# A change to a kernel

A Trainium2 kernel in Tile. Each change is traced through the code before it is run; then its result is given, and at the end why.

## The inputs

From the reference program:

~~~python
D_MODEL = 1024
BATCH = 1
SEQ = 1024
DEPTH = 1
GRID_W = 64
HEAD_DIM_A = 128
N_Q_HEADS_A = 8
N_KV_HEADS_A = 2
ROPE_THETA = 10000.0
Q_BLOCK = 128
HEAD_DIM_B = 64
N_HEADS_PER_DIL = 4
DIL_PAIRS = ((128, 1), (512, 4), (2048, 16))
N_HEADS_B = N_HEADS_PER_DIL * len(DIL_PAIRS)
BAND_BLOCK = 64
N_REL_BUCKETS = 32
REL_MAX_DIST = 1024
D_FF = 4 * D_MODEL
D_PLE = 256
NORM_EPS = 1e-6
NEG_INF = -1e30
SPLIT_SIZES = (
    N_Q_HEADS_A * HEAD_DIM_A,
    N_KV_HEADS_A * HEAD_DIM_A,
    N_KV_HEADS_A * HEAD_DIM_A,
    N_HEADS_B * HEAD_DIM_B,
    N_HEADS_B * HEAD_DIM_B,
    N_HEADS_B * HEAD_DIM_B,
    D_MODEL,
    D_MODEL,
)
D_IN_PROJ = sum(SPLIT_SIZES)
kernel_name = "hybrid_gqa_axialrope_dilated_swa_sqrelu_ple"
_drawn_inputs = setup_inputs
def setup_inputs(seed: int = 0) -> dict:
    key = jax.random.key(seed)
    ks = jax.random.split(key, 20)
    f32 = jnp.float32
    def w(k, shape, fan_in):
        return jax.random.normal(k, shape, f32) * (fan_in ** -0.5)
    def gain(k, shape):
        return 1.0 + 0.05 * jax.random.normal(k, shape, f32)
    return {
        "x": jax.random.normal(ks[0], (BATCH, SEQ, D_MODEL), f32),
        "p": jax.random.normal(ks[1], (DEPTH, BATCH, SEQ, D_PLE), f32),
        "norm_mix_g": gain(ks[2], (DEPTH, D_MODEL)),
        "w_in": w(ks[3], (DEPTH, D_MODEL, D_IN_PROJ), D_MODEL),
        "b_gate": 0.02 * jax.random.normal(ks[4], (DEPTH, 2 * D_MODEL), f32),
        "q_norm_g": gain(ks[5], (DEPTH, HEAD_DIM_A)),
        "k_norm_g": gain(ks[6], (DEPTH, HEAD_DIM_A)),
        "rel_bias": 0.5 * jax.random.normal(ks[7], (N_REL_BUCKETS, N_HEADS_B), f32),
        "w_out_a": w(ks[8], (DEPTH, N_Q_HEADS_A * HEAD_DIM_A, D_MODEL), N_Q_HEADS_A * HEAD_DIM_A),
        "w_out_b": w(ks[9], (DEPTH, N_HEADS_PER_DIL * HEAD_DIM_B, D_MODEL), N_HEADS_PER_DIL * HEAD_DIM_B),
        "w_out": w(ks[10], (DEPTH, D_MODEL, D_MODEL), D_MODEL),
        "norm_mlp_g": gain(ks[11], (DEPTH, D_MODEL)),
        "w_ff1": w(ks[12], (DEPTH, D_MODEL, D_FF), D_MODEL),
        "w_ff2": w(ks[13], (DEPTH, D_FF, D_MODEL), D_FF),
        "norm_ple_g": gain(ks[14], (DEPTH, D_MODEL)),
        "w_ple_gate": w(ks[15], (DEPTH, D_MODEL, D_MODEL), D_MODEL),
        "w_ple": w(ks[16], (DEPTH, D_PLE, D_MODEL), D_PLE),
        "final_norm_g": gain(ks[17], (D_MODEL,)),
    }
def setup_inputs(seed=0):
    import zlib
    import numpy as np
    out = dict(_drawn_inputs(seed))
    spreads = {}
    factors = {'norm_mix_g': 8.0,
     'b_gate': 8.0,
     'q_norm_g': 8.0,
     'k_norm_g': 8.0,
     'norm_ple_g': 200.0,
     'norm_mlp_g': 6.028,
     'p': 3.615,
     'w_ple_gate': 5.135,
     'w_ple': 3.623}
    for name, (base, spread) in spreads.items():
        noise = np.random.default_rng([zlib.crc32(name.encode()), seed]).standard_normal(out[name].shape)
        drawn = base * np.exp(spread * noise) if base else spread * noise
        out[name] = __import__('jax').numpy.asarray(drawn.astype(out[name].dtype))
    for name, factor in factors.items():
        out[name] = (out[name] * factor).astype(out[name].dtype)
    return out
~~~

## The kernel

This version passes the check below. Parts that the changes do not touch are left out, as marked.

~~~python
import math
from contextlib import ExitStack
import numpy as np
import concourse.bass as bass
import concourse.tile as tile
from concourse import mybir
from concourse.masks import make_identity
F32 = mybir.dt.float32
F32R = mybir.dt.float32r
I32 = mybir.dt.int32
AF = mybir.ActivationFunctionType
ALU = mybir.AluOpType
AX = mybir.AxisListType
P = 128
S = 1024
D = 1024
NT = S // P
KD = D // P
GRID_W = 64
HA, HKV, DA = 8, 2, 128
DB = 64
HG = 4
DILS = (1, 4, 16)
BW = 64
FF = 4096
DPLE = 256
EPS = 1e-6
BIG = 1e30
ROPE_THETA = 10000.0
N_REL_BUCKETS = 32
REL_MAX_DIST = 1024
C_QA, C_KA, C_VA = 0, 1024, 1280
C_QB, C_KB, C_VB = 1536, 2304, 3072
C_GA = 3840
NOFF = 512
N_WT = 10
N_GW = 7
def _bucket(rel):
    nb = N_REL_BUCKETS // 2
# ... lines 40 to 64 left out
class Ring:
    def __init__(self, slots):
        self.slots, self.i = list(slots), 0
    def next(self):
        s = self.slots[self.i % len(self.slots)]
        self.i += 1
        return s
class Region:
    def __init__(self, tc, name, dtype, side, space=None):
        kw = {"space": space} if space is not None else {"side": side}
        self.pool = tc.alloc_tile_pool(name=name, bufs=1, **kw)
        self.name, self.dtype, self.n = name, dtype, 0
    def take(self, n):
        self.n += 1
        t = self.pool.tile([P, n], self.dtype, name=f"{self.name}{self.n}")
        return t[:, :]
    def ring(self, k, n):
        return Ring([self.take(n) for _ in range(k)])
    def close(self):
        self.pool.release()
def v3(ap, k):
    return ap.rearrange("p (k c) -> p k c", k=k)
class Winograd:
    SIDE = {1: "a11", 2: "a12", 3: "s4", 4: "a22", 5: "s1", 6: "s2", 7: "s3"}
    def __init__(self, layer, units, ps, outs, sums, operand, a22_units=1):
        self.l, self.nc, self.a22_units = layer, layer.nc, a22_units
        self.units, self.ps, self.outs, self.sums, self.operand = units, ps, outs, sums, operand
    def half(self, n):
        if n == 512:
            x = [self.units.next() for _ in range(self.a22_units)][0]
            return v3(x[:, :512], 4), v3(x[:, 512:], 4)
        return tuple(v3(self.units.next(), 8) for _ in range(2))
    @staticmethod
    def cut(x, i):
        return tuple(a[:, 4 * i:4 * i + 4, :] for a in x)
    def two(self, x, y):
        o = self.half(1024)
        for i, src in enumerate((x, y)):
            self.l.split(*self.cut(o, i), src)
        return self.cut(o, 0), self.cut(o, 1)
    def early(self, j, w):
        raw = v3(self.l.raw2.next(), KD)
# ... lines 107 to 118 left out
    def late(self, raw, s, o):
        o["s3"], o["s4"] = self.two(s[2], s[3])
        o["a22"] = self.half(512)
        self.l.split(*o["a22"], raw[:, 4:8, P:2 * P])
        return o
    def prod(self, a, b):
        ps = self.ps.next()
        for k in range(4):
            self.l.mm3([ps], (a[0][:, k, :], a[1][:, k, :]), [(b[0][:, k, :], b[1][:, k, :])], k == 0, k == 3)
        return ps
    def pair(self, j, ops, finish, dil=1):
        return Pair(self, j, ops, finish, dil)
    def run(self, jobs, cur=None):
        jobs = list(jobs)
        for i, (j, w, finish, dil) in enumerate(jobs):
            if cur is None:
                cur = self.early(j, w)
            p = self.pair(j, cur[2], finish, dil)
            if i == 0:
                self.late(*cur)
            p.mm(1, 2)
            cur = self.early(*jobs[i + 1][:2]) if i + 1 < len(jobs) else None
            p.mm(6, 5)
            p.first()
            if cur:
                self.late(*cur)
            p.mm(7, 3, 4)
            p.second()
class Pair:
    def __init__(self, wino, j, ops, finish, dil):
        self.w, self.nc, self.j, self.o, self.p, self.finish, self.dil = wino, wino.nc, j, ops, {}, finish, dil
        self.u = [wino.outs.next() for _ in range(2)]
        n = S // dil // 2
        self.c = [u.rearrange("p (c l) -> p l c", c=dil)[:, n * h:n * h + n, :] for u in self.u for h in range(2)]
    def mm(self, *which):
        for i in which:
            ps = self.w.prod(self.o[Winograd.SIDE[i]], self.w.operand[i])
            self.p[i] = ps.rearrange("p (l c) -> p l c", c=self.dil)
    def add(self, out, a, i, op=ALU.add):
        self.nc.vector.tensor_tensor(out=self.c[out], in0=self.c[a], in1=self.p[i], op=op)
    def first(self):
        self.nc.scalar.activation(self.c[0], self.p[1], AF.Copy)
        self.add(1, 0, 6)
        self.add(0, 0, 2)
        self.add(3, 1, 5)
    def second(self):
        self.add(2, 1, 7)
        self.add(1, 3, 3)
        self.add(3, 3, 7)
        self.add(2, 2, 4, ALU.subtract)
        for i in (0, 1):
            self.finish(self.j, i, self.u[i])
class Layer:
    def __init__(self, tc, io, scratch):
        self.tc, self.nc, self.io, self.dr = tc, tc.nc, io, scratch
    def load(self, out, in_):
        self.nc.sync.dma_start(out, in_)
    def split(self, hi, lo, src, eng=None):
        self.nc.scalar.activation(hi, src, AF.Copy)
        (eng or self.nc.vector).tensor_tensor(out=lo, in0=src, in1=hi.bitcast(F32), op=ALU.subtract)
    def mm(self, out, lhsT, rhs, start, stop):
        self.nc.tensor.matmul(out, lhsT=lhsT, rhs=rhs, start=start, stop=stop)
    def mm3(self, outs, lhs, rhss, start, stop):
        for i, o in enumerate(outs):
            self.mm(o, lhs[0], rhss[i][0], start, False)
        for i, o in enumerate(outs):
            self.mm(o, lhs[0], rhss[i][1], False, False)
        for i, o in enumerate(outs):
            self.mm(o, lhs[1], rhss[i][0], False, stop)
    def rsqrt(self, y, x, t):
        v = self.nc.vector
        v.tensor_scalar(y.bitcast(I32), x.bitcast(I32), 1, None, op0=ALU.logical_shift_right)
        v.tensor_scalar(y.bitcast(I32), y.bitcast(I32), -1, 0x5F3759DF, op0=ALU.mult, op1=ALU.add)
        for _ in range(3):
            v.tensor_tensor(out=t, in0=y, in1=y, op=ALU.mult)
            v.scalar_tensor_tensor(t, t, -0.5, x, op0=ALU.mult, op1=ALU.mult)
            v.scalar_tensor_tensor(y, t, 1.5, y, op0=ALU.add, op1=ALU.mult)
    def row_rstd(self, x, junk):
        sm = self.small.next()
        ss, xe, y, t = (sm[:, i:i + 1] for i in range(4))
        self.nc.scalar.activation(junk, x, AF.Square, accum_out=ss)
        self.nc.vector.tensor_scalar(xe, ss, 1.0 / D, EPS, op0=ALU.mult, op1=ALU.add)
        self.rsqrt(y, xe, t)
        return y
    def norm_tile(self, x, gain, xs, ps, hi, lo, junk=None):
        nc = self.nc
        r = self.row_rstd(x, xs if junk is None else junk)
        nc.vector.scalar_tensor_tensor(xs, x, r, gain, op0=ALU.mult, op1=ALU.mult)
        for k in range(KD):
            nc.tensor.transpose(ps[:, k * P:(k + 1) * P], xs[:, k * P:(k + 1) * P], self.ident)
        self.split(hi, lo, v3(ps, KD))
    def gain_row(self, out, g):
        self.load(out, bass.AP(tensor=g.tensor, offset=g.offset, ap=[[0, P], [1, g.shape[0]]]))
    def w_chunk(self, w, c0, ring, kd=KD, cols=P):
        raw = v3(self.raw.next(), kd)
        self.load(raw, w[:, c0:c0 + cols].rearrange("(k p) c -> p k c", p=P))
        hi, lo = v3(ring.next(), kd), v3(ring.next(), kd)
        self.split(hi, lo, raw)
        return hi, lo
    def w_rows(self, w, r0, c0, cols, ring, eng=None):
        n = 1024 // cols
        raw = v3(self.raw.next(), n)
        self.load(raw, w[r0 * P:(r0 + n) * P, c0:c0 + cols].rearrange("(k p) c -> p k c", p=P))
        hi, lo = v3(ring.next(), n), v3(ring.next(), n)
        self.split(hi, lo, raw, eng)
        return [(hi[:, i, :], lo[:, i, :]) for i in range(n)]
    def proj_T(self, ps, w, act):
        for k in range(KD):
            self.mm3([ps[:, 0:512], ps[:, 512:1024]], (w[0][:, k, :], w[1][:, k, :]),
                     [(act[0][:, k, h * 512:(h + 1) * 512], act[1][:, k, h * 512:(h + 1) * 512])
                      for h in range(2)], k == 0, k == KD - 1)
    def run(self):
        tc, nc, io = self.tc, self.nc, self.io
        base = Region(tc, "base", F32, "left")
        self.ident = base.take(128)
        make_identity(nc, self.ident)
        self.small = base.ring(8, 16)
        self.bg = base.take(16)
        self.rq = base.take(64)
        self.qss = base.take(64)
        self.qtmp = base.take(64)
        raw = base.take(4096)
        self.raw = Ring([raw[:, 1024 * i:1024 * i + 1024] for i in range(4)])
        self.raw2 = Ring([raw[:, 2048 * i:2048 * i + 2048] for i in range(2)])
        self.gain = base.ring(1, 1024)
        self.g_ring = Ring([base.take(1024), self.gain.slots[0]])
        pad = Region(tc, "pad", F32, "right")
        pad.take(8)
        psum = Region(tc, "psum", F32, None, space=bass.MemoryType.PSUM)
        self.psum = psum.take(4096)
        self.bank = [self.psum[:, i * 512:(i + 1) * 512] for i in range(8)]
        self.bank2 = [self.psum[:, i * 1024:(i + 1) * 1024] for i in range(4)]
        self.mix_inputs()
        self.attend_a()
        self.mix_outputs()
        self.wg, self.rg = [], []
        self.up()
        self.down()
        self.ple()
        pad.close()
        psum.close()
        base.close()
    def mix_inputs(self):
        tc, nc, io = self.tc, self.nc, self.io
        rh = Region(tc, "rh", F32R, "right")
        hT = [v3(rh.take(8192), KD) for _ in range(2)]
        wt = rh.ring(N_WT, 1024)
        w_in = io["w_in"][0]
        ps_v, ps_t = Ring(self.bank[:4]), Ring(self.bank2[2:])
        fw = Region(tc, "fw", F32, "left")
        fx = fw.take(5 * 1024)
        slots = [fx[:, 1024 * i:1024 * i + 1024] for i in range(5)]
        x_ring = Ring(slots + [self.g_ring.slots[0]])
        vst = Ring([self.raw.slots[i][:, o:o + 512] for i in (2, 3) for o in (0, 512)])
        ht = Region(tc, "ht", F32R, "left")
        t14, t32 = (tuple(v3(ht.take(4096), KD) for _ in range(2)) for _ in range(2))
        wv = Region(tc, "wv", F32R, "left")
        gm = self.gain.next()
        w_ring = Ring(wt.slots + [wv.take(1024) for _ in range(2)])
        wa, wb = [], []
        def weights_a(i):
            wa.extend(self.w_rows(w_in, 2 * i, C_VB, 512, w_ring))
        def weights_b(i):
            wb.extend(self.w_rows(w_in, 4 * i, C_VB + 512, 256, w_ring))
        def v_mm(y, w):
            ps = ps_v.next()[:, :512 if w is wa else 256]
            sl = slice(y * P, (y + 1) * P)
            for k in range(KD):
                self.mm3([ps], (hT[0][:, k, sl], hT[1][:, k, sl]), [w[k]], k == 0, k == KD - 1)
            return ps, y, w
        def v_out(ps, y, w):
            sl = slice(y * P, (y + 1) * P)
            n = 512 if w is wa else 256
            st = vst.next()[:, :n]
            nc.scalar.activation(st, ps, AF.Copy)
            vb = self.dr["vb"]
            if w is wa:
                self.load(vb[0:2, sl, :].rearrange("g p e -> p g e"), v3(st, 2))
            else:
                self.load(vb[2, sl, :], st)
        def values(y, w):
            v_out(*v_mm(y, w))
        def gate_out(c, i, u):
            c = 2 * c + i
            nc.scalar.activation(u, u, AF.Identity, bias=self.bg[:, c:c + 1])
            self.load(self.dr["gd"][c], u)
        def q_out(g, i, u):
            nc.scalar.activation(u, u, AF.Copy, scale=-DB ** -0.5)
            self.load(self.dr["qb"][g, i], u)
        def k_out(g, i, u):
            self.load(self.dr["kb"][g, i], u)
        jobs = []
        for g in range(3):
            for c0, fin in ((C_QB, q_out), (C_KB, k_out)):
                jobs.append((g, w_in[:, c0 + 256 * g:c0 + 256 * g + 256], fin, DILS[g]))
        jobs += [(j, w_in[:, C_GA + 256 * j:C_GA + 256 * j + 256], gate_out, 1) for j in range(N_GW)]
        xs, rs = {}, {}
        def fetch(t):
            xs[t] = x_ring.next()
            self.load(xs[t], io["x"][0, t * P:(t + 1) * P, :])
# ... lines 319 to 328 left out
        def norm(t):
            sl = slice(t * P, (t + 1) * P)
            ps, x = ps_t.next(), xs[t]
            nc.vector.scalar_tensor_tensor(x, x, rs[t], gm, op0=ALU.mult, op1=ALU.mult)
            for k in range(KD):
                nc.tensor.transpose(ps[:, k * P:(k + 1) * P], x[:, k * P:(k + 1) * P], self.ident)
            self.split(hT[0][:, :, sl], hT[1][:, :, sl], v3(ps, KD))
            nc.scalar.activation(x, ps, AF.Copy)
# ... lines 337 to 387 left out
        last = v_mm(7, wa), v_mm(7, wb)
        def part(x, k, c):
            return tuple(a[:, 4 * k:4 * k + 4, 512 * c:512 * c + 512] for a in x)
        own = [slots[4]]
# ... lines 392 to 434 left out
        def gates():
            for c in range(2 * N_GW, 2 * KD):
                for h in range(2):
                    yield from gate_half(c, h)
        def operands(g, pair):
            qT, kT, vv = q_ring.next(), k_ring.next(), v_ring.next()
            self.load_qk(g, pair, qT, kT)
            if g == 0 and pair == 0:
                self.bias_tables(bias)
            self.load_v(g, pair, vv)
            return qT, kT, v3(vv, 9)
# ... lines 446 to 448 left out
        with tc.manual_schedule(engines={mybir.EngineType.PE}):
# ... lines 450 to 476 left out
        fa = Region(tc, "fa", F32, "left")
# ... lines 478 to 489 left out
        rh.close()
    def bias_rows(self, tmp, st, ps):
        nc, io = self.nc, self.io
        hot = v3(tmp[0:64, :3 * NOFF], 3)
# ... lines 494 to 513 left out
        def toeplitz(out, g, e0, n_p, n_k):
            v = vec[g]
            self.load(out, bass.AP(tensor=v.tensor, offset=v.offset + e0,
                                   ap=[[NOFF - 1, n_p], [P * NOFF, HG], [1, n_k]]))
# ... lines 518 to 524 left out
    def load_qk(self, g, pair, qT, kT):
        o = BW if g == 0 else 0
        if g == 0:
            self.nc.gpsimd.memset(kT[:, 0:BW], 0.0)
            self.nc.gpsimd.memset(kT[:, BW + S:BW + S + BW], 0.0)
        self.load(qT, self.dr["qb"][g, pair])
        self.load(kT[:, o:o + S], self.dr["kb"][g, pair])
    def load_v(self, g, pair, vv):
        nc = self.nc
        src = self.dr["vb"][g][:, pair * P:(pair + 1) * P]
# ... lines 535 to 549 left out
    def tiles_b(self, g, m):
        if g == 2:
            return [(i, i * P, i) for i in range(4 * m, 4 * m + 4)]
        return [(i, i * P, i) if g == 0 else (i, 256 * m, 2 * m) for i in (2 * m, 2 * m + 1)]
# ... lines 554 to 558 left out
        ps = self.ps_sc.next()
        for j, (i, w0, _) in enumerate(tiles):
# ... lines 561 to 565 left out
        for j, (i, _, _) in enumerate(tiles):
# ... lines 567 to 597 left out
        for j, (_, _, vt) in enumerate(tiles):
# ... lines 599 to 622 left out
    def weights_b(self, mix):
# ... lines 624 to 630 left out
        mx, z, tt = (mix[:, 288 + 32 * i:320 + 32 * i].rearrange("p (t h) -> p t h", t=NT) for i in range(3))
# ... lines 632 to 645 left out
        rows = mix[0:96, 384:512]
        nc.vector.tensor_copy(rows, pw)
        self.load(self.dr["wd"].rearrange("g h (t p) -> (g h t) p", p=P), rows)
    def merge_b(self, ring):
        v, wd = self.nc.vector, self.dr["wd"]
        for pair in range(2):
# ... lines 652 to 666 left out
        nc, io = self.nc, self.io
# ... lines 668 to 670 left out
        for part in range(2):
            self.load(other.rearrange("p (h i d) -> p h i d", h=2, i=2)[:, :, part, :],
                      bass.AP(tensor=g.tensor, offset=g.offset + 32 * (1 - part), ap=[[0, P], [64, 2], [1, 32]]))
        for tab, src, gg in ((tabs[0], "rope_cos", own), (tabs[1], "rope_sin", other)):
# ... lines 675 to 681 left out
        for part in range(2):
# ... lines 683 to 690 left out
        ps_a, ps_t = Ring(self.bank[4:]), Ring(self.bank[2:4] + self.bank[:1])
# ... lines 692 to 735 left out
    def attend_a(self):
# ... lines 737 to 743 left out
        p_ring = Ring([f.take(1024) for f in (f0, f1) for _ in range(4)])
# ... lines 745 to 771 left out
        def weights(u, probs, kc, o):
            pp = t_ps.next()
            for j in range(4):
                nc.tensor.transpose(pp[:, j * P:(j + 1) * P], probs[j][:, kc * P:(kc + 1) * P], self.ident)
            pt = pt_ring.next()
            pt = (pt[:, 0:512], pt[:, 512:1024])
            self.split(pt[0], pt[1], pp)
            return u, pt, kc, o
        def values(u, pt, kc, o):
            kv = u // 2 // (HA // HKV)
            self.mm3([o], tuple(self.vA[i][:, kc, kv * P:(kv + 1) * P] for i in range(2)), [pt],
                     kc == 0, kc == NT - 1)
        def finish(u, o):
            h, half = divmod(u, 2)
            ou, rb = ou_ring.next(), rb_ring.next()
            nc.scalar.activation(ou, o, AF.Copy)
            rden = dens[u][:, 4:8]
            nc.vector.reciprocal(rden, dens[u][:, 0:4])
            for j in range(4):
                self.load(self.dr["rd"][u, j], rden[:, j:j + 1])
            rd = self.dr["rd"][u]
            self.load(rb, bass.AP(tensor=rd.tensor, offset=rd.offset, ap=[[0, P], [1, 512]]))
            nc.vector.tensor_tensor(out=ou, in0=ou, in1=rb, op=ALU.mult)
            hs = slice(half * 512, half * 512 + 512)
            self.split(self.oA[0][:, h, hs], self.oA[1][:, h, hs], ou)
# ... lines 797 to 799 left out
        def flush():
            while late:
                args = late.pop(0)
                values(*args)
                if args[2] == NT - 1:
                    finish(args[0], args[3])
# ... lines 806 to 822 left out
        for region in (rp, fp, f1, f0, self.rq_pool, self.kv):
            region.close()
    def merged_b(self):
        for pair in range(2):
            ob = self.raw.next()
            self.load(ob, self.dr["ob"][pair])
            self.split(self.oB[0][:, pair, :], self.oB[1][:, pair, :], ob)
    def mix_outputs(self):
        tc, nc, io = self.tc, self.nc, self.io
        rm, rwt, wo0 = (Region(tc, n, d, "left") for n, d in (("m", F32), ("rwt", F32R), ("wo", F32R)))
        self.left = [rm, rwt, wo0]
# ... lines 834 to 837 left out
        g_ring = fg.ring(4, 1024)
# ... lines 839 to 862 left out
        self.rc = Region(tc, "rc", F32R, "right")
        self.rf = [Region(tc, n, F32, "right") for n in ("rfa", "rfb")]
        fx = Region(tc, "fx", F32, "right")
        self.wc = self.rc.ring(6, 2048)
# ... lines 867 to 870 left out
        gm = self.gain.next()
        self.gain_row(gm, io["norm_mlp_g"][0])
        for k in range(KD):
            if k >= 4:
                s = self.wc.next()
                wo.append((s[:, :1024], s[:, 1024:]))
            raw = self.raw.next()
            self.load(raw, io["w_out"][0][k * P:(k + 1) * P, :])
            self.split(wo[k][0], wo[k][1], raw)
        ps_m, ps_t = Ring(self.bank2[:2]), Ring(self.bank2[2:])
        def scale(t, x, xs):
            r = self.row_rstd(x, xs)
            nc.vector.scalar_tensor_tensor(xs, x, r, gm, op0=ALU.mult, op1=ALU.mult)
        def turn(t, xs):
            sl = slice(t % 4 * P, t % 4 * P + P)
            ps = ps_t.next()
            for k in range(KD):
                nc.tensor.transpose(ps[:, k * P:(k + 1) * P], xs[:, k * P:(k + 1) * P], self.ident)
            for i in range(2):
                nc.scalar.activation(hf[2 * i + t // 4][:, :, sl], v3(ps[:, 512 * i:512 * i + 512], 4), AF.Copy)
        for t in range(NT):
            sl = slice(t * P, (t + 1) * P)
            x, xs = x_ring.next(), x_ring.next()
            self.load(x, io["x"][0, sl, :])
            mt = [v3(wt.next(), KD) for _ in range(2)]
            for k in ((slice(0, 7), slice(7, 8)) if t < 2 else (slice(0, 8),)):
                self.split(mt[0][:, k, :], mt[1][:, k, :], m[:, k, sl])
            ps = ps_m.next()
            for k in range(KD):
                self.mm3([ps[:, 0:512], ps[:, 512:1024]], (mt[0][:, k, :], mt[1][:, k, :]),
                         [tuple(w[:, h * 512:(h + 1) * 512] for w in wo[k]) for h in range(2)],
                         k == 0, k == KD - 1)
            nc.vector.tensor_tensor(out=x, in0=x, in1=ps, op=ALU.add)
            self.load(self.dr["x1"][sl, :], x)
            scale(t, x, xs)
            if t:
                turn(t - 1, last)
            last = xs
        turn(NT - 1, last)
        fx.close()
        for region in self.left[::-1]:
            region.close()
    def up(self):
        tc, nc, io = self.tc, self.nc, self.io
        w1 = io["w_ff1"][0]
        left = []
        def pair_tile(name, n):
            region = Region(tc, name, F32R, "left")
            left.append(region)
            return [tuple(v3(region.take(2048), 4) for _ in range(2)) for _ in range(n)]
        b11, b21 = pair_tile("ha", 2)
        b22, t1 = pair_tile("hb", 2)
        t2, t3, t4 = pair_tile("hc", 3)
        f11, f12, f21, f22 = (v3(a, 4) for a in self.hf)
        tiles = [a[:, o:o + 1024] for a in (self.hf[i] for i in (0, 3, 1, 2)) for o in (0, 1024)]
        s_hf, s_own = tiles[6:], [self.g_ring.slots[0], self.rs]
        def relu2(j, i, u):
            nc.scalar.activation(u, u, AF.Relu)
            nc.scalar.activation(u, u, AF.Square)
            self.load(self.dr["u"][2 * j + i], u)
        def job(j):
            return j, w1[:, 256 * j:256 * j + 256], relu2, 1
        v = nc.vector
        n_pair = FF // 256
        wi = Winograd(self, Ring([x[:, o:o + 1024] for x in self.wc.slots for o in (0, 1024)]), Ring(self.bank),
                      Ring(tiles[:6]), lambda j: s_hf if j and j % 2 == 0 else s_own,
                      {1: b11, 2: b21, 3: b22, 4: t4, 5: t1, 6: t2, 7: t3}, a22_units=2)
        self.split(*b11, f11)
        self.split(*b21, f21)
        x0 = wi.early(*job(0)[:2])
        wi.late(*x0)
        v.tensor_tensor(out=f11, in0=f12, in1=f11, op=ALU.subtract)
        self.split(*t1, f11)
        x1 = wi.early(*job(1)[:2])
        nc.gpsimd.tensor_tensor(out=f12, in0=f22, in1=f12, op=ALU.subtract)
        self.split(*b22, f22)
        v.tensor_tensor(out=f22, in0=f22, in1=f11, op=ALU.subtract)
        self.split(*t2, f22)
        self.split(*t3, f12)
        v.tensor_tensor(out=f21, in0=f22, in1=f21, op=ALU.subtract)
        self.split(*t4, f21)
        a, b = wi.pair(0, x0[2], relu2), wi.pair(1, x1[2], relu2)
        for which in (1, 2), (5,), (6,):
            a.mm(*which)
            b.mm(*which)
        a.first()
        b.first()
        wi.late(*x1)
        a.mm(7, 3, 4)
        a.second()
        cur = wi.early(*job(2)[:2])
        b.mm(7, 3, 4)
        b.second()
        wi.run([job(j) for j in range(2, n_pair)], cur)
        for region in left[::-1]:
            region.close()
    def down(self):
        tc, nc, io = self.tc, self.nc, self.io
        w2 = io["w_ff2"][0]
        v, g = nc.vector, nc.gpsimd
        fs, fa, fr = (Region(tc, n, F32, "left") for n in ("fsum", "facc", "fraw"))
        self.fs = fs
        st = [fs.take(1024) for _ in range(8)]
        acc = [fa.take(2048) for _ in range(7)]
        raw = Ring([self.raw2.slots[0], self.hf[2], self.raw2.slots[1], self.hf[1], self.hf[0], self.hf[3]]
                   + [fr.take(2048) for _ in range(2)])
        ps_r = Ring(self.bank2)
        nb = FF // 512
        x = self.x = st
        def fetch(b):
            t = [v3(raw.next(), 2) for _ in range(4)]
            r0 = 4 * b
            for i in range(2):
                self.load(t[i], self.dr["u"][r0 + 2 * i:r0 + 2 * i + 2].rearrange("c p t -> p c t"))
                self.load(t[2 + i], w2[(r0 + 2 * i) * P:(r0 + 2 * i + 2) * P, :].rearrange("(c p) d -> p c d", p=P))
            return t
        def plan(b, t):
            a11, a12, a21, a22 = (t[i][:, :, 512 * j:512 * j + 512] for j in range(2) for i in range(2))
            b11, b12, b21, b22 = (t[2 + i][:, :, 512 * j:512 * j + 512] for i in range(2) for j in range(2))
            s1, s2, s3, s4, t1, t2, t3, t4 = (v3(a, 2) for a in st)
            h = g if b else v
            g.tensor_tensor(out=s1, in0=a21, in1=a22, op=ALU.add)
            h.tensor_tensor(out=t1, in0=b12, in1=b11, op=ALU.subtract)
            g.tensor_tensor(out=s2, in0=s1, in1=a11, op=ALU.subtract)
            h.tensor_tensor(out=t2, in0=b22, in1=t1, op=ALU.subtract)
            g.tensor_tensor(out=s4, in0=a12, in1=s2, op=ALU.subtract)
            g.tensor_tensor(out=s3, in0=a11, in1=a21, op=ALU.subtract)
            h.tensor_tensor(out=t3, in0=b22, in1=b12, op=ALU.subtract)
            h.tensor_tensor(out=t4, in0=t2, in1=b21, op=ALU.subtract)
            return [(0, a11, b11), (1, a12, b21), (4, s1, t1), (5, s2, t2), (2, s4, b22), (6, s3, t3), (3, a22, t4)]
        def cut(src, eng=None):
            d = self.wc.next()
            hi, lo = v3(d[:, :1024], 2), v3(d[:, 1024:], 2)
            self.split(hi, lo, src, eng)
            return hi, lo
        def product(i, a, b, first):
            ca, cb = cut(a), cut(b)
            for h in range(2):
                ps = ps_r.next()
                for q in range(2):
                    sl = slice((2 * h + q) * P, (2 * h + q + 1) * P)
                    for k in range(2):
                        self.mm3([ps[:, q * 512:(q + 1) * 512]], (ca[0][:, k, sl], ca[1][:, k, sl]),
                                 [(cb[0][:, k, :], cb[1][:, k, :])], k == 0, k == 1)
                o = acc[i][:, h * 1024:(h + 1) * 1024]
                if first:
                    nc.scalar.activation(o, ps, AF.Copy)
                else:
                    v.tensor_tensor(out=o, in0=o, in1=ps, op=ALU.add)
        for b in range(nb - 1):
            for i, pa, pb in plan(b, fetch(b)):
                product(i, pa, pb, b == 0)
        t = fetch(nb - 1)
        self.rf[1].close()
        self.ple_weights(0)
        w = []
        for i in range(4):
            d = self.wc.next()
            w.append((d[:, :1024], d[:, 1024:]))
            self.split(w[i][0], w[i][1], t[2 + i // 2][:, i % 2, :], g)
        us = Ring([d[:, o:o + 1024] for d in (self.wc.next(), self.wc.next()) for o in (0, 1024)])
        def gather(eng, t, c, add, sub=()):
            p = slice(t % 4 * 512, t % 4 * 512 + 512)
            o = x[t][:, 512 * c:512 * c + 512]
            for i in add:
                eng.tensor_tensor(out=o, in0=o, in1=acc[i][:, p], op=ALU.add)
            for i in sub:
                eng.tensor_tensor(out=o, in0=o, in1=acc[i][:, p], op=ALU.subtract)
        for r in range(NT):
            self.load(x[r], self.dr["x1"][r * P:(r + 1) * P, :])
        for r in range(NT):
            sl = slice(r * P, (r + 1) * P)
            p = slice(r % 4 * 512, r % 4 * 512 + 512)
            ub = us.next()
            hi, lo = v3(ub[:, :512], 4), v3(ub[:, 512:], 4)
            for i in range(2):
                self.split(hi[:, 2 * i:2 * i + 2, :], lo[:, 2 * i:2 * i + 2, :], t[i][:, :, sl])
            if r < 4:
                v.tensor_tensor(out=acc[5][:, p], in0=acc[5][:, p], in1=acc[0][:, p], op=ALU.add)
                gather(g, r, 0, (0, 1))
                gather(v, r, 1, (5, 4, 2))
            else:
                g.tensor_tensor(out=acc[6][:, p], in0=acc[6][:, p], in1=acc[5][:, p], op=ALU.add)
                gather(g, r, 0, (6,), (3,))
                gather(v, r, 1, (6, 4))
            ps = ps_r.next()
            for i in range(4):
                self.mm3([ps[:, 0:512], ps[:, 512:1024]], (hi[:, i, :], lo[:, i, :]),
                         [tuple(a[:, 512 * h:512 * h + 512] for a in w[i]) for h in range(2)], i == 0, i == 3)
            v.tensor_tensor(out=x[r], in0=x[r], in1=ps, op=ALU.add)
        fr.close()
        fa.close()
    def ple_weights(self, part):
        rg = Region(self.tc, f"rg{part}", F32R, ("right", "left")[part])
        for k in (range(3), range(3, KD))[part]:
            raw = self.raw.next()
            self.load(raw, self.io["w_ple_gate"][0][k * P:(k + 1) * P, :])
            w = rg.take(1024), rg.take(1024)
            self.split(w[0], w[1], raw)
            self.wg.append(w)
        self.rg.append(rg)
    def ple(self):
        tc, nc, io = self.tc, self.nc, self.io
        self.ple_weights(1)
        wg = self.wg
        fy = Region(tc, "fy", F32, "left")
        cu = [s[:, o:o + 1024] for s in self.wc.slots for o in (0, 1024)]
        wpu = cu[2:6]
        act, pa = Ring(cu[6:10]), Ring(cu[10:12])
        wp = []
        for k in range(2):
            wp += self.w_rows(io["w_ple"][0], k, 0, 1024, Ring(wpu[2 * k:2 * k + 2]))
        gp = self.gain.next()
        self.gain_row(gp, io["norm_ple_g"][0])
        st = Ring([fy.take(1024) for _ in range(3)] + self.raw.slots[:3])
        p_ring = Ring([self.raw.slots[3][:, 256 * i:256 * i + 256] for i in range(4)])
        gf = self.g_ring.slots[0]
        self.gain_row(gf, io["final_norm_g"])
        ps_t, ps_g, ps_p = Ring(self.bank2[:1]), Ring(self.bank[2:6]), Ring(self.bank[6:])
        out = io["out"][0]
        def prepare(t):
            sl = slice(t * P, (t + 1) * P)
            pr = p_ring.next()
            self.load(pr, io["p"][0, 0, sl, :])
            ps = ps_t.next()
            for c in range(2):
                nc.tensor.transpose(ps[:, c * P:(c + 1) * P], pr[:, c * P:(c + 1) * P], self.ident)
            pu = pa.next()
            pT = [v3(pu[:, 256 * i:256 * i + 256], 2) for i in range(2)]
            self.split(pT[0], pT[1], v3(ps[:, :256], 2))
            hi, lo = v3(act.next(), KD), v3(act.next(), KD)
            self.norm_tile(self.x[t], gp, st.next(), ps_t.next(), hi, lo)
            return pT, hi, lo
        def finish(t, pT, hi, lo):
            s, y = st.next(), st.next()
            sm = self.small.next()
            for c in range(2):
                cs = slice(c * 512, c * 512 + 512)
                pg, pp = ps_g.next(), ps_p.next()
                for k in range(KD):
                    self.mm3([pg], (hi[:, k, :], lo[:, k, :]), [tuple(w[:, cs] for w in wg[k])],
                             k == 0, k == KD - 1)
                nc.scalar.activation(s[:, cs], pg, AF.Sigmoid)
                for k in range(2):
                    self.mm3([pp], (pT[0][:, k, :], pT[1][:, k, :]), [tuple(w[:, cs] for w in wp[k])],
                             k == 0, k == 1)
                nc.vector.tensor_tensor(out=s[:, cs], in0=s[:, cs], in1=pp, op=ALU.mult)
                nc.vector.tensor_tensor(out=s[:, cs], in0=s[:, cs], in1=self.x[t][:, cs], op=ALU.add)
                nc.scalar.activation(y[:, cs], s[:, cs], AF.Square, accum_out=sm[:, c:c + 1])
            xe, r, tt = sm[:, 2:3], sm[:, 3:4], sm[:, 4:5]
            nc.vector.tensor_tensor(out=xe, in0=sm[:, 0:1], in1=sm[:, 1:2], op=ALU.add)
            nc.vector.tensor_scalar(xe, xe, 1.0 / D, EPS, op0=ALU.mult, op1=ALU.add)
            self.rsqrt(r, xe, tt)
            for c in range(2):
                cs = slice(c * 512, c * 512 + 512)
                nc.vector.scalar_tensor_tensor(y[:, cs], s[:, cs], r, gf[:, cs], op0=ALU.mult, op1=ALU.mult)
                self.load(out[t * P:(t + 1) * P, cs], y[:, cs])
        ready = prepare(0)
        for t in range(NT):
            nxt = prepare(t + 1) if t + 1 < NT else None
            finish(t, *ready)
            ready = nxt
        fy.close()
        for region in (self.rg[1], self.rg[0], self.fs, self.rf[0], self.rc):
            region.close()
_INS = ["x", "p", "norm_mix_g", "w_in", "b_gate", "q_norm_g", "k_norm_g", "rel_bias",
        "w_out_a", "w_out_b", "w_out", "norm_mlp_g", "w_ff1", "w_ff2",
        "norm_ple_g", "w_ple_gate", "w_ple", "final_norm_g"]
def build(nc, shapes):
    io = {}
    for name, (shape, dt) in shapes.items():
        io[name[3:]] = nc.dram_tensor(name, shape, dt, kind="ExternalInput").ap()
    io["out"] = nc.dram_tensor("out_0_dram", (1, S, D), F32, kind="ExternalOutput").ap()
    scratch = {}
    for name, shape in (("vb", (3, S, 256)), ("qb", (3, 2, P, S)), ("kb", (3, 2, P, S)),
                        ("row", (3, HG, NOFF)), ("vec", (3, HG, P, NOFF)),
                        ("ub", (3, 2, P, S)), ("nd", (3, S, 2 * HG)), ("wd", (3, HG, S)), ("ob", (2, P, S)), ("gd", (16, P, S)), ("qd", (HA, P, S)),
                        ("rd", (2 * HA, 4, P)), ("x1", (S, D)), ("u", (FF // P, P, S))):
        scratch[name] = nc.dram_tensor("s_" + name, shape, F32, kind="Internal").ap()
    with tile.TileContext(nc) as tc:
        Layer(tc, io, scratch).run()
def kernel(**inputs):
    import concourse.bacc as bacc
    from concourse.bass_utils import run_bass_kernel_spmd
    nc = bacc.Bacc("TRN2", target_bir_lowering=False, num_devices=1, dynamic_dma_scratch_size=1024)
    arrays, shapes = {}, {}
    for name in _INS:
        arrays["in_" + name] = np.ascontiguousarray(inputs[name])
    for name, a in shape_constants().items():
        arrays["in_" + name] = a
    for name, a in arrays.items():
        shapes[name] = (a.shape, mybir.dt.from_np(a.dtype))
    build(nc, shapes)
    r = run_bass_kernel_spmd(nc, [arrays], core_ids=[0])
    return r.results[0]["out_0_dram"]
~~~

## The check

Each version is built for the chip and then run in the instruction-level simulator with its race detector on. The run must end, and the outputs must be finite and agree with the reference within bounds. A version can fail by a data race, a semaphore race, a deadlock, NaN or inf, wrong values, a read of memory that it has not written, or a refusal by the build. The simulator fills memory that was never written with NaN and refuses most reads of bytes that still belong to an earlier tile. Tile gives a tile its slot at its first write; tiles of one tag take their slots in the order in which the code first writes them, while other ready work may be reordered; a deadlock over slots is found when the kernel is built. The race detector takes semaphore waits and drains, with what follows from them, as order. Queue order serves between TensorE's matmuls and transposes, except in the row-tile case below; on another engine it does not order a compute instruction's write after an earlier compute instruction's read, whatever the distance. It also counts as data races, when nothing orders them, two engines on one PSUM bank and 32-partition quadrant, reads included; two matmuls from different row tiles of one tiling mode into one bank and quadrant; and two Pool instructions in which different Q7 cores both read or both write the same 16 partitions, the cores being counted from each operand's start partition. A wait on an engine's compute instruction covers its earlier compute instructions. Most reads of SBUF or PSUM bytes last written under another tensor's name are refused, padding included.

## Change 1, to the kernel above

~~~diff
--- before.py
+++ after.py
@@ -251,10 +251,8 @@
         self.mix_inputs()
         self.attend_a()
         self.mix_outputs()
-        self.wg, self.rg = [], []
         self.up()
         self.down()
-        self.ple()
         pad.close()
         psum.close()
         base.close()
@@ -924,10 +922,33 @@
         f11, f12, f21, f22 = (v3(a, 4) for a in self.hf)
         tiles = [a[:, o:o + 1024] for a in (self.hf[i] for i in (0, 3, 1, 2)) for o in (0, 1024)]
         s_hf, s_own = tiles[6:], [self.g_ring.slots[0], self.rs]
+        def presplit():
+            spare = self.gain.next()
+            raw, hi = spare[:, :512], spare[:, 512:].bitcast(F32R)
+            w2, wg, wp = io["w_ff2"][0], io["w_ple_gate"][0], io["w_ple"][0]
+            chunks = [("w2s", k, w2[FF - 512 + k * P:][:P]) for k in range(4)]
+            chunks += [("wgs", k, wg[k * P:][:P]) for k in range(KD)] + [("wps", k, wp[k * P:][:P]) for k in range(2)]
+            for name, k, src in chunks:
+                for o in (0, 512):
+                    self.load(raw, src[:, o:o + 512])
+                    self.split(hi, raw.bitcast(F32R), raw)
+                    yield
+                    for i, a in enumerate((hi, raw.bitcast(F32R))):
+                        self.load(self.dr[name][k, i, :, o:o + 512], a)
+        pre = presplit()
         def relu2(j, i, u):
             nc.scalar.activation(u, u, AF.Relu)
             nc.scalar.activation(u, u, AF.Square)
-            self.load(self.dr["u"][2 * j + i], u)
+            c = 2 * j + i
+            next(pre, None)
+            if c < FF // P - 4:
+                self.load(self.dr["u"][c], u)
+                return
+            hi = self.gain.next()
+            hi, lo = hi.bitcast(F32R), u.bitcast(F32R)
+            self.split(hi, lo, u)
+            for n, a in enumerate((hi, lo)):
+                self.load(self.dr["us"][c - FF // P + 4, n], a)
         def job(j):
             return j, w1[:, 256 * j:256 * j + 256], relu2, 1
         v = nc.vector
@@ -968,8 +989,7 @@
         tc, nc, io = self.tc, self.nc, self.io
         w2 = io["w_ff2"][0]
         v, g = nc.vector, nc.gpsimd
-        fs, fa, fr = (Region(tc, n, F32, "left") for n in ("fsum", "facc", "fraw"))
-        self.fs = fs
+        fs, fa, fr = (Region(tc, n, F32, s) for n, s in (("fsum", "left"), ("facc", "left"), ("fraw", "right")))
         st = [fs.take(1024) for _ in range(8)]
         acc = [fa.take(2048) for _ in range(7)]
         raw = Ring([self.raw2.slots[0], self.hf[2], self.raw2.slots[1], self.hf[1], self.hf[0], self.hf[3]]
@@ -1020,119 +1040,149 @@
         for b in range(nb - 1):
             for i, pa, pb in plan(b, fetch(b)):
                 product(i, pa, pb, b == 0)
-        t = fetch(nb - 1)
-        self.rf[1].close()
-        self.ple_weights(0)
-        w = []
-        for i in range(4):
-            d = self.wc.next()
-            w.append((d[:, :1024], d[:, 1024:]))
-            self.split(w[i][0], w[i][1], t[2 + i // 2][:, i % 2, :], g)
-        us = Ring([d[:, o:o + 1024] for d in (self.wc.next(), self.wc.next()) for o in (0, 1024)])
-        def gather(eng, t, c, add, sub=()):
+        def halves(home):
+            return home[:, :1024], home[:, 1024:]
+        def fetch_hl(home, src):
+            for i, a in enumerate(halves(home)):
+                self.load(a, src[i])
+            return halves(home)
+        def fetch_u(home, n, i):
+            self.load(v3(home, 2), self.dr["us"][2 * n:2 * n + 2, i].rearrange("c p t -> p c t"))
+            return v3(home, 2)
+        def fetch_x(*rows):
+            for r in rows:
+                self.load(x[r], self.dr["x1"][r * P:(r + 1) * P, :])
+        for region in (fr, *self.rf[::-1]):
+            region.close()
+        rpa, rw = Region(tc, "rpa", F32R, "right"), Region(tc, "rw", F32R, "right")
+        pa = rpa.ring(2, 512)
+        rw_ = [rw.take(2048) for _ in range(7)]
+        wc = [self.wc.slots[(self.wc.i + 2 + i) % 6] for i in range(6)]
+        w2s, wgs = self.dr["w2s"], self.dr["wgs"]
+        u = [[fetch_u(home, n, i) for n, home in enumerate(homes)] for i, homes in enumerate((rw_[1:3], rw_[5:]))]
+        w = [fetch_hl(rw_[0], w2s[0])]
+        fetch_x(0, 4, 1, 5)
+        w.append(fetch_hl(rw_[3], w2s[1]))
+        fetch_x(3)
+        w.append(fetch_hl(rw_[4], w2s[2]))
+        fetch_x(2, 6)
+        w.append(fetch_hl(wc[0], w2s[3]))
+        gp = self.gain.next()
+        self.gain_row(gp, io["norm_ple_g"][0])
+        wg = [fetch_hl(wc[1], wgs[0])]
+        fetch_x(7)
+        wg += [fetch_hl(wc[2 + i], wgs[1 + i]) for i in range(2)]
+        def gather(t, c, add, sub=()):
             p = slice(t % 4 * 512, t % 4 * 512 + 512)
             o = x[t][:, 512 * c:512 * c + 512]
             for i in add:
-                eng.tensor_tensor(out=o, in0=o, in1=acc[i][:, p], op=ALU.add)
+                v.tensor_tensor(out=o, in0=o, in1=acc[i][:, p], op=ALU.add)
             for i in sub:
-                eng.tensor_tensor(out=o, in0=o, in1=acc[i][:, p], op=ALU.subtract)
-        for r in range(NT):
-            self.load(x[r], self.dr["x1"][r * P:(r + 1) * P, :])
-        for r in range(NT):
-            sl = slice(r * P, (r + 1) * P)
+                v.tensor_tensor(out=o, in0=o, in1=acc[i][:, p], op=ALU.subtract)
+        def sums(r):
             p = slice(r % 4 * 512, r % 4 * 512 + 512)
-            ub = us.next()
-            hi, lo = v3(ub[:, :512], 4), v3(ub[:, 512:], 4)
-            for i in range(2):
-                self.split(hi[:, 2 * i:2 * i + 2, :], lo[:, 2 * i:2 * i + 2, :], t[i][:, :, sl])
             if r < 4:
                 v.tensor_tensor(out=acc[5][:, p], in0=acc[5][:, p], in1=acc[0][:, p], op=ALU.add)
-                gather(g, r, 0, (0, 1))
-                gather(v, r, 1, (5, 4, 2))
+                gather(r, 0, (0, 1))
+                gather(r, 1, (5, 4, 2))
             else:
-                g.tensor_tensor(out=acc[6][:, p], in0=acc[6][:, p], in1=acc[5][:, p], op=ALU.add)
-                gather(g, r, 0, (6,), (3,))
-                gather(v, r, 1, (6, 4))
+                v.tensor_tensor(out=acc[6][:, p], in0=acc[6][:, p], in1=acc[5][:, p], op=ALU.add)
+                gather(r, 0, (6,), (3,))
+                gather(r, 1, (6, 4))
+        def row(r):
+            sl = slice(r * P, (r + 1) * P)
             ps = ps_r.next()
             for i in range(4):
-                self.mm3([ps[:, 0:512], ps[:, 512:1024]], (hi[:, i, :], lo[:, i, :]),
+                n, k = divmod(i, 2)
+                self.mm3([ps[:, 0:512], ps[:, 512:1024]], (u[0][n][:, k, sl], u[1][n][:, k, sl]),
                          [tuple(a[:, 512 * h:512 * h + 512] for a in w[i]) for h in range(2)], i == 0, i == 3)
             v.tensor_tensor(out=x[r], in0=x[r], in1=ps, op=ALU.add)
-        fr.close()
-        fa.close()
-    def ple_weights(self, part):
-        rg = Region(self.tc, f"rg{part}", F32R, ("right", "left")[part])
-        for k in (range(3), range(3, KD))[part]:
-            raw = self.raw.next()
-            self.load(raw, self.io["w_ple_gate"][0][k * P:(k + 1) * P, :])
-            w = rg.take(1024), rg.take(1024)
-            self.split(w[0], w[1], raw)
-            self.wg.append(w)
-        self.rg.append(rg)
-    def ple(self):
-        tc, nc, io = self.tc, self.nc, self.io
-        self.ple_weights(1)
-        wg = self.wg
-        fy = Region(tc, "fy", F32, "left")
-        cu = [s[:, o:o + 1024] for s in self.wc.slots for o in (0, 1024)]
-        wpu = cu[2:6]
-        act, pa = Ring(cu[6:10]), Ring(cu[10:12])
-        wp = []
-        for k in range(2):
-            wp += self.w_rows(io["w_ple"][0], k, 0, 1024, Ring(wpu[2 * k:2 * k + 2]))
-        gp = self.gain.next()
-        self.gain_row(gp, io["norm_ple_g"][0])
-        st = Ring([fy.take(1024) for _ in range(3)] + self.raw.slots[:3])
-        p_ring = Ring([self.raw.slots[3][:, 256 * i:256 * i + 256] for i in range(4)])
-        gf = self.g_ring.slots[0]
-        self.gain_row(gf, io["final_norm_g"])
-        ps_t, ps_g, ps_p = Ring(self.bank2[:1]), Ring(self.bank[2:6]), Ring(self.bank[6:])
-        out = io["out"][0]
-        def prepare(t):
-            sl = slice(t * P, (t + 1) * P)
-            pr = p_ring.next()
-            self.load(pr, io["p"][0, 0, sl, :])
-            ps = ps_t.next()
-            for c in range(2):
-                nc.tensor.transpose(ps[:, c * P:(c + 1) * P], pr[:, c * P:(c + 1) * P], self.ident)
-            pu = pa.next()
-            pT = [v3(pu[:, 256 * i:256 * i + 256], 2) for i in range(2)]
-            self.split(pT[0], pT[1], v3(ps[:, :256], 2))
-            hi, lo = v3(act.next(), KD), v3(act.next(), KD)
-            self.norm_tile(self.x[t], gp, st.next(), ps_t.next(), hi, lo)
-            return pT, hi, lo
-        def finish(t, pT, hi, lo):
-            s, y = st.next(), st.next()
-            sm = self.small.next()
-            for c in range(2):
-                cs = slice(c * 512, c * 512 + 512)
-                pg, pp = ps_g.next(), ps_p.next()
-                for k in range(KD):
-                    self.mm3([pg], (hi[:, k, :], lo[:, k, :]), [tuple(w[:, cs] for w in wg[k])],
-                             k == 0, k == KD - 1)
-                nc.scalar.activation(s[:, cs], pg, AF.Sigmoid)
-                for k in range(2):
-                    self.mm3([pp], (pT[0][:, k, :], pT[1][:, k, :]), [tuple(w[:, cs] for w in wp[k])],
-                             k == 0, k == 1)
-                nc.vector.tensor_tensor(out=s[:, cs], in0=s[:, cs], in1=pp, op=ALU.mult)
-                nc.vector.tensor_tensor(out=s[:, cs], in0=s[:, cs], in1=self.x[t][:, cs], op=ALU.add)
-                nc.scalar.activation(y[:, cs], s[:, cs], AF.Square, accum_out=sm[:, c:c + 1])
-            xe, r, tt = sm[:, 2:3], sm[:, 3:4], sm[:, 4:5]
-            nc.vector.tensor_tensor(out=xe, in0=sm[:, 0:1], in1=sm[:, 1:2], op=ALU.add)
-            nc.vector.tensor_scalar(xe, xe, 1.0 / D, EPS, op0=ALU.mult, op1=ALU.add)
-            self.rsqrt(r, xe, tt)
-            for c in range(2):
-                cs = slice(c * 512, c * 512 + 512)
-                nc.vector.scalar_tensor_tensor(y[:, cs], s[:, cs], r, gf[:, cs], op0=ALU.mult, op1=ALU.mult)
-                self.load(out[t * P:(t + 1) * P, cs], y[:, cs])
-        ready = prepare(0)
+        ple = Ple(self, gp, wg, wc[4:], pa, [self.raw.slots[i] for i in (0, 1, 2)], self.raw.slots[3])
+        with tc.manual_schedule(engines={mybir.EngineType.PE}):
+            for r in range(4):
+                sums(r)
+                row(r)
+                sums(r + 4)
+            fa.close()
+            rg = Region(tc, "rg", F32R, "left")
+            rg_ = [rg.take(2048) for _ in range(7)]
+            for r in range(4, NT):
+                if r == 4:
+                    wg += [fetch_hl(rg_[i], wgs[3 + i]) for i in range(5)]
+                    ple.wp = [fetch_hl(rg_[5 + i], self.dr["wps"][i]) for i in range(2)]
+                row(r)
+                if r == 4:
+                    ple.scale(0)
+                elif r == 6:
+                    ple.turn(0)
+                    ple.scale(1)
+            rw.close()
+            fy = Region(tc, "fy", F32, "right")
+            ple.run(fy.ring(12, 1024))
+        for region in (rg, fs, fy, rpa, self.rc):
+            region.close()
+class Ple:
+    def __init__(self, layer, gain, wg, act, pa, xs, p):
+        self.l, self.nc, self.gain, self.wg = layer, layer.nc, gain, wg
+        self.act, self.pa, self.xs = Ring(act), pa, Ring(xs)
+        self.p_ring = Ring([p[:, 256 * i:256 * i + 256] for i in range(4)])
+        self.ps_t, self.ps_g, self.ps_p = Ring(layer.bank2[:1]), Ring(layer.bank[2:6]), Ring(layer.bank[6:])
+        self.n, self.ready = {}, {}
+    def scale(self, t):
+        l, nc = self.l, self.nc
+        pr, xs, x = self.p_ring.next(), self.xs.next(), l.x[t]
+        l.load(pr, l.io["p"][0, 0, t * P:(t + 1) * P, :])
+        r = l.row_rstd(x, xs)
+        nc.vector.scalar_tensor_tensor(xs, x, r, self.gain, op0=ALU.mult, op1=ALU.mult)
+        self.n[t] = pr, xs
+    def turn(self, t):
+        l, nc = self.l, self.nc
+        pr, xs = self.n.pop(t)
+        ps = self.ps_t.next()
+        for c in range(2):
+            nc.tensor.transpose(ps[:, c * P:(c + 1) * P], pr[:, c * P:(c + 1) * P], l.ident)
+        pu, unit = self.pa.next(), self.act.next()
+        pT = [v3(pu[:, 256 * i:256 * i + 256], 2) for i in range(2)]
+        l.split(pT[0], pT[1], v3(ps[:, :256], 2))
+        ps = self.ps_t.next()
+        for k in range(KD):
+            nc.tensor.transpose(ps[:, k * P:(k + 1) * P], xs[:, k * P:(k + 1) * P], l.ident)
+        hi, lo = (v3(unit[:, 1024 * i:1024 * i + 1024], KD) for i in range(2))
+        l.split(hi, lo, v3(ps, KD))
+        self.ready[t] = pT, hi, lo
+    def run(self, st):
+        l, self.st = self.l, st
+        self.gf = l.g_ring.slots[0]
+        l.gain_row(self.gf, l.io["final_norm_g"])
         for t in range(NT):
-            nxt = prepare(t + 1) if t + 1 < NT else None
-            finish(t, *ready)
-            ready = nxt
-        fy.close()
-        for region in (self.rg[1], self.rg[0], self.fs, self.rf[0], self.rc):
-            region.close()
+            if t + 1 < NT:
+                self.turn(t + 1)
+            if t + 2 < NT:
+                self.scale(t + 2)
+            self.finish(t, *self.ready.pop(t))
+    def finish(self, t, pT, hi, lo):
+        l, nc, v = self.l, self.nc, self.nc.vector
+        s, y = self.st.next(), self.st.next()
+        sm = l.small.next()
+        for c in range(2):
+            cs = slice(c * 512, c * 512 + 512)
+            pg, pp = self.ps_g.next(), self.ps_p.next()
+            for k in range(KD):
+                l.mm3([pg], (hi[:, k, :], lo[:, k, :]), [tuple(w[:, cs] for w in self.wg[k])], k == 0, k == KD - 1)
+            nc.scalar.activation(s[:, cs], pg, AF.Sigmoid)
+            for k in range(2):
+                l.mm3([pp], (pT[0][:, k, :], pT[1][:, k, :]), [tuple(w[:, cs] for w in self.wp[k])], k == 0, k == 1)
+            v.tensor_tensor(out=s[:, cs], in0=s[:, cs], in1=pp, op=ALU.mult)
+            v.tensor_tensor(out=s[:, cs], in0=s[:, cs], in1=l.x[t][:, cs], op=ALU.add)
+            nc.scalar.activation(y[:, cs], s[:, cs], AF.Square, accum_out=sm[:, c:c + 1])
+        xe, r, tt = sm[:, 2:3], sm[:, 3:4], sm[:, 4:5]
+        v.tensor_tensor(out=xe, in0=sm[:, 0:1], in1=sm[:, 1:2], op=ALU.add)
+        v.tensor_scalar(xe, xe, 1.0 / D, EPS, op0=ALU.mult, op1=ALU.add)
+        l.rsqrt(r, xe, tt)
+        for c in range(2):
+            cs = slice(c * 512, c * 512 + 512)
+            v.scalar_tensor_tensor(y[:, cs], s[:, cs], r, self.gf[:, cs], op0=ALU.mult, op1=ALU.mult)
+            l.load(l.io["out"][0][t * P:(t + 1) * P, cs], y[:, cs])
 _INS = ["x", "p", "norm_mix_g", "w_in", "b_gate", "q_norm_g", "k_norm_g", "rel_bias",
         "w_out_a", "w_out_b", "w_out", "norm_mlp_g", "w_ff1", "w_ff2",
         "norm_ple_g", "w_ple_gate", "w_ple", "final_norm_g"]
@@ -1145,8 +1195,10 @@
     for name, shape in (("vb", (3, S, 256)), ("qb", (3, 2, P, S)), ("kb", (3, 2, P, S)),
                         ("row", (3, HG, NOFF)), ("vec", (3, HG, P, NOFF)),
                         ("ub", (3, 2, P, S)), ("nd", (3, S, 2 * HG)), ("wd", (3, HG, S)), ("ob", (2, P, S)), ("gd", (16, P, S)), ("qd", (HA, P, S)),
-                        ("rd", (2 * HA, 4, P)), ("x1", (S, D)), ("u", (FF // P, P, S))):
-        scratch[name] = nc.dram_tensor("s_" + name, shape, F32, kind="Internal").ap()
+                        ("rd", (2 * HA, 4, P)), ("x1", (S, D)), ("u", (FF // P - 4, P, S)),
+                        ("us", (4, 2, P, S)), ("w2s", (4, 2, P, D)), ("wgs", (KD, 2, P, D)), ("wps", (2, 2, P, D))):
+        dt = F32R if name in ("us", "w2s", "wgs", "wps") else F32
+        scratch[name] = nc.dram_tensor("s_" + name, shape, dt, kind="Internal").ap()
     with tile.TileContext(nc) as tc:
         Layer(tc, io, scratch).run()
 def kernel(**inputs):
~~~

### Trace

1. The diff, hunk by hunk.
 - `run`: drops `self.wg, self.rg` and `self.ple()`.
 - `up`: adds the generator `presplit`, working in the one slot of `self.gain` (raw half, hi half as F32R). It splits 14 row chunks of w2, w_ple_gate and w_ple, and stores hi and lo to `w2s`, `wgs`, `wps`. `relu2` advances it and, for the last four c, stores split activations to `us`.
 - `down`: moves `fraw` to the right side. The last block now reads the split scratch into the new region `rw` (7x2048), the rotated `wc` slots and later `rg` (7x2048); the new region `rpa` (2x512) goes to `Ple`. All sums move to VectorE, and the PE order is set by `manual_schedule`.
 - New class `Ple` with `scale`, `turn`, `run`, `finish`; region `fy` moves right with 12x1024.
 - `build`: shrinks `u` to 28 chunks and adds `us`, `w2s`, `wgs`, `wps` with dtype F32R.

2. Generator count. The chunks are 4 + 8 + 2 = 14, with two column halves each, so there are 28 yields. `relu2` runs for c = 0..31: c = 0,1 from `a.second()`, 2,3 from `b.second()`, and 4..31 from `wi.run`. At c = 0 `next(pre, None)` loads `raw`, splits and stops at the yield. At c = 1 it resumes with the two stores of half 0, then loads and splits half 1. At c = 27 the 28th split is made. At c = 28 the last two stores are issued and the generator ends; `None` absorbs that. Are all halves stored? Yes, before `hi = self.gain.next()` at c = 28 takes the same slot.

3. Does the single slot of `self.gain` clash? `self.gain.next()` always returns slot 0 of a one-slot ring, so `raw`, `hi` and the later full-width `hi` share one tile. Their accesses go through one tile handle, and Tile tracks RAW, WAR and WAW on it. `s_own` uses `self.g_ring.slots[0]`, which is `base.take(1024)`, a different tile. The earlier reader `gm` in `mix_outputs` is on the same handle. No unordered access appears.

4. In-place split: `self.split(hi, raw.bitcast(F32R), raw)` runs ScalarE `activation(hi, raw, Copy)`, then VectorE `out=lo, in0=src, in1=hi.bitcast(F32)` with lo on the bytes of src. Input and output start at the same address and are walked with the same pattern, so each element is read before it is replaced. `hi.bitcast(F32)` returns to the tile's own dtype. The values are the right ones.

5. The stores: `for i, a in enumerate((hi, raw.bitcast(F32R))): self.load(self.dr[name][k, i, :, o:o + 512], a)`. `load` is `self.nc.sync.dma_start(out, in_)`, so the issuer is SP, the HWDGE path. The source `a` is F32R. The destination's dtype is set in `build`: `dt = F32R if name in ("us", "w2s", "wgs", "wps") else F32`. Do equal dtypes on both sides make this a plain copy? The Trainium skill, in DMA: Bandwidth & Descriptors, states that a float32r source is read as float32, so a float32r destination always counts as a cast, and that a casting DMA is limited to GpSimd's SWDGE. It adds that this limit is enforced when the kernel is built. The name match in `build` therefore does not turn the transfer into a copy: the source counts as float32, the destination as float32r, and the queue is SP.

6. How does the printed passing code load its operands? `w_rows` loads into `self.raw` (F32, from `base`) and then calls `split` into an F32R ring. `w_chunk`, `merged_b`, the `w_out` loop and the old `ple_weights` do likewise. `down`'s old `fetch` loads `u` into F32 slots. Old scratch is all F32. No printed DMA there has an F32R destination, so nothing printed contradicts step 5; the loads of `load_qk` and `load_v` go to tiles whose dtype is in left-out lines.

7. The same form recurs. `self.load(self.dr["us"][c - FF // P + 4, n], a)` stores F32R to F32R. `fetch_hl(rw_[0], w2s[0])` and `fetch_u` load F32R DRAM into `rw`, `wc` and `rg`, all F32R regions. Each one is a float32r destination issued from `nc.sync`. The first traced is at c = 1: 128 x 512 of `w2s[0, 0]`.

8. Space at the new peak, in bytes per partition. `base`: 128 + 128 + 16 + 192 + 4096 + 1024 + 1024 = 6608 words, 26432. `fs` 32768, `fa` 57344. Right: `pad` 32, `rc` 49152, `rpa` 4096, `rw` 57344. The sum is 227168, against 224 KiB = 229376, leaving 2208. `dynamic_dma_scratch_size=1024` leaves 1184 if it is counted in bytes per partition. That fits on this reading. Later, `rg` (57344) replaces `fa`, and `fy` (49152) replaces the larger `rw`.

9. Region order. Right stack: `pad`, `rc`, `rfa`, `rfb`, `fr`. The close loop `(fr, *self.rf[::-1])` pops from the top. Then `rpa`, `rw`; `rw` closes, `fy` opens. The final order `rg, fs, fy, rpa, self.rc` is last-in first-out on each side. The `hf` tiles in `rf` have no reader after the seven blocks.

10. Indices. `us[2n:2n+2, i]` with n = 0,1 covers chunks 0..3, which are c = 28..31; `w2[FF - 512 + k * P:]` gives the matching rows. `fetch_x` covers 0,4,1,5,3,2,6,7, all eight. `wc` takes six distinct slots: w[3] in wc[0], wg[0..2] in wc[1..3], act in wc[4:]. `wg[3..7]` takes rg_[0..4], and `wp` takes rg_[5..6].

11. Sums: for r < 4, `acc[5] += acc[0]` precedes `acc[6] += acc[5]` in `sums(r + 4)` on the same columns, as the old order had it. `gather` lists are unchanged. `sums(r)` comes before `row(r)`, and x[r] is complete after `row(r)`.

12. PE order: `turn(0)` comes after row 6 and needs `scale(0)`, issued after row 4, which needs x[0] from row 0. In `run`, `turn(1)` needs `scale(1)`, issued at r = 6. For t = 0 the order is turn(1), scale(2), finish(0). Every PE instruction waits only on work before it in code order, so no cycle forms.

13. Weighing. The dataflow, indices, slots and ordering hold. What does not is the DMA form of step 5: float32r destinations on the SP queue, a cast limited to GpSimd, met while the kernel is traced, before any simulation. It is certain on every schedule. The forecast is a refusal by the build at the first `w2s` store.

Verdict before the run: the build refuses it (chance of passing: 22 in 100).

### Result

The version was refused by the build.

~~~text
ValueError: only gpsimd can initiate dmas that cast (dtypes that differ, or float32r to float32r), but attempted to cast in_=AP(tensor=Tile(name='base15_76', shape=VecI64([128, 1024]), dtype=dt.float32r, base_partition=0, manual_sbuf_range=None, manual_base_name=None, donated_from=None), offset=512, ap=[[1024, 128], [1, 512]], const_val=None, runtime_checks=(), dep_tracking_offset=None) to out=AP(tensor=DRamTensorHandle(name='s_w2s', shape=VecI64([4, 2, 128, 1024]), dtype=dt.float32r, base_partition=0, manual_sbuf_range=None, manual_base_name=None, donated_from=None), offset=0, ap=[[1024, 128], [1, 512]], const_val=None, runtime_checks=(), dep_tracking_offset=None)
  line 170, in second: self.finish(self.j, i, self.u[i])
  line 943, in relu2: next(pre, None)
  line 937, in presplit: self.load(self.dr[name][k, i, :, o:o + 512], a)
  line 175, in load: self.nc.sync.dma_start(out, in_)
~~~

## Trying a fix

Step 5 found this fault: `load` sends the `[128, 512]` hi half of `base15_76` (offset 512) to `s_w2s` from `nc.sync`, float32r to float32r. Step 7 names the other sites. The four float32r transfers must issue from `nc.gpsimd`, keeping `w2s`, `wgs`, `wps`, `us` and their rounded operands float32r.

~~~diff
--- before.py
+++ after.py
@@ -935,5 +935,5 @@
                     yield
                     for i, a in enumerate((hi, raw.bitcast(F32R))):
-                        self.load(self.dr[name][k, i, :, o:o + 512], a)
+                        nc.gpsimd.dma_start(self.dr[name][k, i, :, o:o + 512], a)
         pre = presplit()
         def relu2(j, i, u):
@@ -949,5 +949,5 @@
             self.split(hi, lo, u)
             for n, a in enumerate((hi, lo)):
-                self.load(self.dr["us"][c - FF // P + 4, n], a)
+                nc.gpsimd.dma_start(self.dr["us"][c - FF // P + 4, n], a)
         def job(j):
             return j, w1[:, 256 * j:256 * j + 256], relu2, 1
@@ -1045,8 +1045,8 @@
         def fetch_hl(home, src):
             for i, a in enumerate(halves(home)):
-                self.load(a, src[i])
+                g.dma_start(a, src[i])
             return halves(home)
         def fetch_u(home, n, i):
-            self.load(v3(home, 2), self.dr["us"][2 * n:2 * n + 2, i].rearrange("c p t -> p c t"))
+            g.dma_start(v3(home, 2), self.dr["us"][2 * n:2 * n + 2, i].rearrange("c p t -> p c t"))
             return v3(home, 2)
         def fetch_x(*rows):
~~~

All four float32r forms now come from the engine allowed to cast, and a second rounding leaves the values alone. The new risk is the small descriptor scratch, `dynamic_dma_scratch_size=1024`: a `us` load has 256 rows, about 16 per DMA engine, which should fit. The space total of step 8 is unchanged, but its small margin and the new regions have not yet been tried by a build. A pass is somewhat likelier than not. Chance of passing: 60 in 100.

The patched version passed the check.

The run confirms that the build accepts all four transfers from `nc.gpsimd`, that `dynamic_dma_scratch_size=1024` suffices, and that the outputs stay within bounds. It was not run on a chip. The patch cures the fault and gives up only SP as issuer. The "must issue from `nc.gpsimd`" holds while the transfers stay float32r, as the try keeps them; with F32 scratch, stores of float32 views would by the rule be plain copies on SP. No hunk was tested alone.

## Why change 1 failed

The deciding rule is a Trainium skill rule, from DMA: Bandwidth & Descriptors, which step 5 applies: only GpSimd may issue a casting DMA, and a float32r destination always casts.

`load` stood on SP before the change as well. The transfers printed there with known dtypes go to F32 tiles, F32 scratch or the F32 output, and `split`, not a DMA, makes the float32r operands, so no such DMA was needed.

On a chip. The build refuses this version, so no program exists and nothing reaches a chip.

The trace in hindsight. The forecast of a refusal was right. Step 5 decided it, by reading equal float32r dtypes as a cast on SP; step 7 placed the first refusal at c = 1 on `w2s[0, 0]`, which the message confirms. "All sums" in step 1 holds only for the sums after the seven blocks: `plan` keeps its `g` operations. The recounts hold: 28 yields, 6608 words in `base`, 227168 bytes at the peak, 2208 left. Step 6 left `load_qk` and `load_v` open because their tiles are made in left-out lines. It also counted the `hf` slots of the old `fetch` as F32, and step 9 placed the `hf` tiles in `rf`, though the lines that make them are left out. Space, region order and PE order were not tried in the refused version; the patched version shares those lines and passed. No second fault showed.

To carry over. When a change stores split float32r operands to DRAM and reads them back, check each DMA's destination dtype and issuing engine: float32r to float32r counts as a cast, which only GpSimd may issue.
